# A change to a kernel

A Trainium2 kernel in Tile for eight cores. Each change is traced through the code before it is run; then its result is given, and at the end why.

## The inputs

From the reference program:

~~~python
D_MODEL = 1024
BATCH = 1
SEQ = 1024
DEPTH = 1
D_MIX = D_MODEL
DIL_HEAD_DIM = 64
DIL_HEADS = (D_MIX // 2) // DIL_HEAD_DIM
DIL_WIDTH = DIL_HEADS * DIL_HEAD_DIM
DIL_BRANCHES = ((128, 1), (512, 4), (2048, 16))
MLA_NOPE = 128
MLA_ROPE = 64
MLA_QK_DIM = MLA_NOPE + MLA_ROPE
MLA_V_DIM = 128
MLA_HEADS = (D_MIX - DIL_WIDTH) // MLA_V_DIM
MLA_WIDTH = MLA_HEADS * MLA_V_DIM
MLA_Q_RANK = 256
MLA_KV_RANK = 128
ROPE_BASE = 10000.0
REL_BUCKETS = 32
REL_MAX_DIST = 2048
D_FF = 2816
FFN_RESID = 0.5
Q_BLOCK = 128
EPS = 1e-6
IN_COLS = 3 * DIL_WIDTH + MLA_Q_RANK + MLA_KV_RANK + MLA_ROPE
kernel_name = "hymba_dilated_mla_macaron"
_drawn_inputs = setup_float32
def setup_float32(seed: int = 0) -> dict:
    key = jax.random.key(0)
    ks = jax.random.split(key, 24)
    f32 = jnp.float32
    def w(k, shape, fan_in):
        return jax.random.normal(k, (DEPTH,) + shape, f32) * fan_in ** -0.5
    def g(k, dim):
        return 1.0 + 0.02 * jax.random.normal(k, (DEPTH, dim), f32)
    return {
        "x": jax.random.normal(ks[0], (BATCH, SEQ, D_MODEL), f32),
        "ffn1_norm": g(ks[1], D_MODEL),
        "ffn1_w_gate": w(ks[2], (D_MODEL, D_FF), D_MODEL),
        "ffn1_w_up": w(ks[3], (D_MODEL, D_FF), D_MODEL),
        "ffn1_w_down": w(ks[4], (D_FF, D_MODEL), D_FF),
        "mix_norm": g(ks[5], D_MODEL),
        "w_in": w(ks[6], (D_MODEL, IN_COLS), D_MODEL),
        "dil_q_norm": g(ks[7], DIL_HEAD_DIM),
        "dil_k_norm": g(ks[8], DIL_HEAD_DIM),
        "rel_bias": 0.2 * jax.random.normal(ks[9], (DIL_HEADS, REL_BUCKETS), f32),
        "mla_q_a_norm": g(ks[10], MLA_Q_RANK),
        "mla_w_q_b": w(ks[11], (MLA_Q_RANK, MLA_HEADS * MLA_QK_DIM), MLA_Q_RANK),
        "mla_kv_a_norm": g(ks[12], MLA_KV_RANK),
        "mla_w_kv_b": w(ks[13], (MLA_KV_RANK, MLA_HEADS * (MLA_NOPE + MLA_V_DIM)), MLA_KV_RANK),
        "mla_q_norm": g(ks[14], MLA_QK_DIM),
        "mla_k_norm": g(ks[15], MLA_QK_DIM),
        "out_norm_dil": g(ks[16], DIL_WIDTH),
        "out_norm_mla": g(ks[17], MLA_WIDTH),
        "w_out": w(ks[18], (D_MIX, D_MODEL), D_MIX),
        "ffn2_norm": g(ks[19], D_MODEL),
        "ffn2_w_gate": w(ks[20], (D_MODEL, D_FF), D_MODEL),
        "ffn2_w_up": w(ks[21], (D_MODEL, D_FF), D_MODEL),
        "ffn2_w_down": w(ks[22], (D_FF, D_MODEL), D_FF),
    }
def setup_float32(seed=0):
    import zlib
    import numpy as np
    out = dict(_drawn_inputs(seed))
    spreads = {}
    factors = {'ffn1_norm': 4.865,
     'dil_q_norm': 5.832,
     'dil_k_norm': 6.389,
     'mla_q_a_norm': 5.551,
     'mla_kv_a_norm': 3.82,
     'mla_q_norm': 6.075,
     'mla_k_norm': 6.414,
     'out_norm_dil': 107.705,
     'out_norm_mla': 113.059,
     'ffn2_norm': 27.362,
     'rel_bias': 3.199}
    for name, (base, spread) in spreads.items():
        noise = np.random.default_rng([zlib.crc32(name.encode()), seed]).standard_normal(out[name].shape)
        drawn = base * np.exp(spread * noise) if base else spread * noise
        out[name] = __import__('jax').numpy.asarray(drawn.astype(out[name].dtype))
    for name, factor in factors.items():
        out[name] = (out[name] * factor).astype(out[name].dtype)
    return out
def setup_inputs():
    return {k: jnp.asarray(v).astype(jnp.bfloat16) for k, v in setup_float32(0).items()}
~~~

## The kernel

This version passes the check below. Parts that the changes do not touch are left out, as marked.

~~~python
import math
import ml_dtypes
import numpy as np
from concourse import bass, mybir
BF = mybir.dt.bfloat16
F16 = mybir.dt.float16
F32 = mybir.dt.float32
AF = mybir.ActivationFunctionType
ALU = mybir.AluOpType
AX = mybir.AxisListType
EPS = 1e-6
NEG = -30000.0
G = [list(range(8))]
def input_shard_spec():
    return {
        "x": (None, "core_a", None),
        "ffn1_w_gate": (None, None, ("core_b", "hbm")),
        "ffn1_w_up": (None, None, ("core_b", "hbm")),
        "ffn1_w_down": (None, ("core_b", "hbm"), None),
        "rel_bias": (("core_a", "core_b", "hbm"), None),
    }
def _bucket(dist):
    max_exact = 16
    d = np.maximum(dist, 1).astype(np.float32)
    large = max_exact + (np.log(d / max_exact) / np.log(2048 / max_exact) * 16).astype(np.int32)
    large = np.minimum(large, 31)
    return np.where(dist < max_exact, dist, large).astype(np.int32)
# ... lines 28 to 31 left out
    mult = (dc <= 128).astype(int) + ((dc % 4 == 0) & (dc <= 512)) + (dc % 16 == 0)
# ... lines 33 to 63 left out
def kernel(tc, ins, outs):
    nc = tc.nc
    out = outs[0]
    PE, V, S, P, SY = nc.tensor, nc.vector, nc.scalar, nc.gpsimd, nc.sync
# ... lines 68 to 77 left out
    def after(ins, on, sync=False):
        tc.add_manual_dep(ins.ins, on.ins.name, mybir.DependencyInfo(mybir.DependencyClass.Sync if sync else mybir.DependencyClass.NoSync, mybir.DependencyReason.DATA))
        return ins
    last_tab = [None]
    def tab(ins):
        if last_tab[0] is not None:
            after(ins, last_tab[0])
        last_tab[0] = ins
        return ins
    class Seq:
        def __init__(self, eng):
            self.eng, self.last = eng, None
        def __getattr__(self, name):
            f = getattr(self.eng, name)
            def g(*a, **k):
                ins = f(*a, **k)
                if self.last is not None:
                    after(ins, self.last)
                self.last = ins
                return ins
            return g
    from contextlib import ExitStack
    with ExitStack() as st:
        cst = st.enter_context(tc.sbuf_pool(name="cst", bufs=1))
        wk = st.enter_context(tc.sbuf_pool(name="wk", bufs=2))
        big = st.enter_context(tc.sbuf_pool(name="big", bufs=1))
        dram = st.enter_context(tc.tile_pool(name="dram", bufs=1, space=bass.MemoryType.DRAM))
        def bt(shape, off, name, dt=BF):
            return big.tile(shape, dt, name=name, offset=off)
        HF = F16
# ... lines 108 to 120 left out
        w_out = bt([128, 8, 1024], 0, "w_out")
# ... lines 122 to 125 left out
        identb = cst.tile([128, 128], BF, name="identb")
# ... lines 127 to 130 left out
        nrm1 = cst.tile([8, 128], BF, name="nrm1")
        S.dma_start(out=nrm1[:], in_=ins["ffn1_norm"][0:1, :].rearrange("o (k p) -> (o k) p", p=128))
        tab(S.preload_act_table_set("natural_log_exp_and_others"))
        epsT = cst.tile([128, 1], F32, name="epsT")
        V.memset(epsT[:], EPS)
        nrm = cst.tile([32, 128], BF, name="nrm")
# ... lines 137 to 147 left out
        def rows(name, r0, k, w=128, lo=0):
            P.dma_start(out=nrm[r0:r0 + k, 0:w], in_=ins[name][0:1, lo:lo + k * w].rearrange("o (k p) -> (o k) p", p=w))
# ... lines 150 to 163 left out
        pmask = cst.tile([128, 2], F32, name="pmask")
# ... lines 165 to 167 left out
        rb = cst.tile([34, 1], BF, name="rb")
# ... lines 169 to 172 left out
        esel = cst.tile([128, 4, 128], HF, name="esel")
        P.dma_start(out=esel[:], in_=c_esel[:, :, :])
        jsel = cst.tile([64, 2, 128], F32, name="jsel")
        P.dma_start(out=jsel[:], in_=c_jsel[:, :, :])
        nhalf = cst.tile([128, 1], F32, name="nhalf")
        P.memset(nhalf[:], -0.5)
        maskt = cst.tile([128, 256], HF, name="maskt")
        SY.dma_start(out=maskt[:], in_=c_mask[bass.ds(pid & 1, 1), :, :].rearrange("o p f -> (o p) f"))
        rope = cst.tile([128, 64], F32, name="rope")
        SY.dma_start(out=rope[:], in_=c_rope[bass.ds(pid, 1), :, :].rearrange("o p f -> (o p) f"))
        rg = cst.tile([128, 2, 64], BF, name="rg")
# ... lines 184 to 192 left out
        CH = [(0, 512), (512, 512), (1024, 512), (1536, 512), (2048, 512), (2560, 256)]
# ... lines 194 to 196 left out
        def pre(ins):
            if last_pre[0] is not None:
                after(ins, last_pre[0])
            if gate_on[0] is not None:
                after(ins, gate_on[0], True)
            last_pre[0] = ins
        def load_g(i):
            lo, n = CH[i]
            g2[i] = bt([128, 8, n], offs[i], f"g2_{i}")
            pre(SY.dma_start(out=g2[i][:], in_=g2d[:, :, lo:lo + n]))
        def load_u(i):
            lo, n = CH[i]
            u2w[i] = bt([128, 8, n], offs[i] + 16 * n, f"u2_{i}")
            pre(SY.dma_start(out=u2w[i][:], in_=u2d[:, :, lo:lo + n]))
        wd2k = {}
        def load_d(i, off, n=4):
            a = bt([128, n, 1024], off, f"wd2_{i}")
            pre(SY.dma_start(out=a[:], in_=d2d[:, 4 * i:4 * i + n, :]))
            for k in range(n):
                wd2k[4 * i + k] = a[:, k, :]
        load_g(0); load_u(0)
        def rsq(dst, src, dim, bias, eng=S):
            tab(eng.activation(out=dst, in_=src, func=AF.Ln, scale=1.0 / dim, bias=bias))
            tab(eng.activation(out=dst, in_=dst, func=AF.Exp, scale=-0.5))
        ident = cst.tile([128, 128], F16, name="ident")
        gT1 = cst.tile([128, 8], F32, name="gT1")
        gT = cst.tile([128, 32], F32, name="gT")
        ps = tc.psum_pool(name="ps1", bufs=1, reuse_waits="tile")
        with ps as pp:
            V.tensor_copy(ident[:], identb[:])
            gps = pp.tile([128, 8], BF, name="gps", tag="tp", bufs=2)
            PE.transpose(gps[:], nrm1[:], identb[0:8, 0:8])
            V.tensor_copy(gT1[:], gps[:])
            rx = cst.tile([128, 4], F32, name="rx")
            sx = cst.tile([128, 4], F32, name="sx")
            xn, tps = [], []
            def nrm_x(b):
                if b % 2 == 0:
                    junk = wk.tile([128, 1024], BF, name="junk", bufs=1)
                    S.activation(out=junk[:], in_=xh[:, b, :], func=AF.Square, accum_out=sx[:, b:b + 1])
                else:
                    junk2 = wk.tile([128, 1024], BF, name="junk2", bufs=1)
                    V.tensor_tensor_reduce(out=junk2[:], in0=xh[:, b, :], in1=xh[:, b, :], scale=1.0, scalar=0.0, op0=ALU.mult, op1=ALU.add, accum_out=sx[:, b:b + 1])
                rsq(rx[:, b:b + 1], sx[:, b:b + 1], 1024, epsT[:])
                t = bt([128, 1024], xn_o + 2048 * (b % 2), f"xn{b}", HF)
                V.tensor_scalar(out=t[:], in0=xh[:, b, :], scalar1=rx[:, b:b + 1], scalar2=None, op0=ALU.mult)
                tp = pp.tile([128, 8, 128], HF, name="tp", tag="tp", bufs=2)
                for k in range(8):
                    PE.transpose(tp[:, k, :], t[:, 128 * k:128 * (k + 1)], ident[:])
                tps.append(tp)
            def ev_x(b):
                tp, bs = tps[b], slice(128 * b, 128 * (b + 1))
                nv = 5
                V.tensor_tensor(out=xT[:, 0:nv, bs], in0=tp[:, 0:nv], in1=gT1[:, 0:nv].unsqueeze(2).to_broadcast([128, nv, 128]), op=ALU.mult)
                for k in range(nv, 8):
                    S.activation(out=xT[:, k, bs], in_=tp[:, k], func=AF.Copy, scale=gT1[:, k:k + 1])
            nrm_x(0); nrm_x(1); ev_x(0); ev_x(1)
            pgu = [[pp.tile([128, 512], F32, name="pg", tag="A", bufs=4) for _ in range(2)] for _ in range(2)]
            def gu_half(m, h):
                for w, t in ((wg, pgu[m][0]), (wu, pgu[m][1])):
                    for k in range(8):
                        PE.matmul(t[:, 256 * h:256 * (h + 1)], w[:, k, 128 * m:128 * (m + 1)], xT[:, k, 256 * h:256 * (h + 1)], start=k == 0, stop=k == 7)
# ... lines 259 to 265 left out
            def prep_a():
                gps = pp.tile([128, 32], BF, name="gps", tag="tp", bufs=2)
                after(PE.transpose(gps[:], nrm[:], identb[0:32, 0:32]), last_h[0])
                V.tensor_copy(gT[:], gps[:])
                gd = cst.tile([128, 1], F32, name="gd")
                V.scalar_tensor_tensor(out=gd[:], in0=gT[:, 27:28], scalar=-0.125, in1=gT[:, 28:29], op0=ALU.mult, op1=ALU.mult)
                gn = cst.tile([128, 1], F32, name="gn")
                V.scalar_tensor_tensor(out=gn[:], in0=gT[:, 29:30], scalar=192 ** -0.5, in1=gT[:, 30:31], op0=ALU.mult, op1=ALU.mult)
                return gd, gn
            tb = cst.tile([128, 1024], F16, name="tb")
            def prep_tb():
                rbb = wk.tile([34, 128], BF, name="rbb", bufs=1)
                after(V.tensor_copy(rbb[:], rb[:].to_broadcast([34, 128])), last_h[0])
                gdr = dram.tile([128, 1152], F16, name="gdr")
                grow = bt([128, 1152], 4096, "grow", F16)
                for c in range(3):
                    cs = slice(384 * c, 384 * (c + 1))
                    pb = pp.tile([128, 384], F32, name="pb", tag="B", bufs=2)
                    PE.matmul(pb[:], rbb[:], oh[:, cs], start=True, stop=True)
                    V.tensor_scalar(out=grow[:, cs], in0=pb[:], scalar1=-1.0, scalar2=None, op0=ALU.mult)
                SY.dma_start(out=gdr[:, :], in_=grow[:])
                gap = gdr[:]
                SY.dma_start(out=tb[:], in_=bass.AP(gap.tensor, gap.offset + 127, [[1151, 128], [1, 1024]]))
            rt = cst.tile([128, 2, 2, 64], F32, name="rt")
            def prep_rope():
                cosb, sinb = rope[:, 0:32], rope[:, 32:64]
                for i, sc in ((0, 192 ** -0.5), (1, 1.0)):
                    after(V.scalar_tensor_tensor(out=rt[:, i, 0, 0:32], in0=rg[:, i, 0:32], scalar=sc, in1=cosb, op0=ALU.mult, op1=ALU.mult), last_h[0])
                    after(V.scalar_tensor_tensor(out=rt[:, i, 0, 32:64], in0=rg[:, i, 32:64], scalar=sc, in1=cosb, op0=ALU.mult, op1=ALU.mult), last_h[0])
                    after(V.scalar_tensor_tensor(out=rt[:, i, 1, 0:32], in0=rg[:, i, 32:64], scalar=-sc, in1=sinb, op0=ALU.mult, op1=ALU.mult), last_h[0])
                    after(V.scalar_tensor_tensor(out=rt[:, i, 1, 32:64], in0=rg[:, i, 0:32], scalar=sc, in1=sinb, op0=ALU.mult, op1=ALU.mult), last_h[0])
            for m in range(5):
                if m < 2:
                    pg, pu = pgu[m]
                else:
                    pg = pp.tile([128, 512], F32, name="pg", tag="A", bufs=4)
                    pu = pp.tile([128, 512], F32, name="pu", tag="A", bufs=4)
# ... lines 303 to 305 left out
                sg = wk.tile([128, 512], HF, name="sg")
                tab(S.activation(out=sg[:], in_=pg[:], func=AF.Silu))
                last_h[0] = V.tensor_tensor(out=h1[:, m, :], in0=pu[:], in1=sg[:], op=ALU.mult)
                if m == 3:
# ... lines 310 to 313 left out
            pg = pp.tile([128, 512], F32, name="pg", tag="A", bufs=4)
            for k in range(8):
                PE.matmul(pg[:], wl[:, k, :], xT[:, k, :], start=k == 0, stop=k == 7)
            sg = wk.tile([128, 512], HF, name="sg")
            tab(S.activation(out=sg[64:128, :], in_=pg[0:64, :], func=AF.Silu))
            V.tensor_tensor(out=h1[64:128, 5, :], in0=pg[64:128, :], in1=sg[64:128, :], op=ALU.mult)
            tab(S.preload_act_table_set("natural_log_exp_and_others"))
            CP = [(0, 512), (512, 256), (768, 256)]
            x1 = cst.tile([128, 1024], F32, name="x1")
            with tc.collective(replica_groups=G, shared_outs=[r_[:] for r_ in rcv], sems=3) as cc:
                for c, (lo, w) in enumerate(CP):
                    cs = slice(lo, lo + w)
                    for b in range(4):
                        pd = pp.tile([128, 512], F32, name="pd", tag="B", bufs=2)
                        for k in range(6):
                            PE.matmul(pd[:, 0:w], h1[:, k, 128 * b:128 * (b + 1)], wd[:, k, cs], start=k == 0, stop=k == 5)
                        V.scalar_tensor_tensor(out=snd[c][:, b, :], in0=xh[:, b, cs], scalar=0.5, in1=pd[:, 0:w], op0=ALU.mult, op1=ALU.add)
                    inc = cc.remote_dma_broadcast_einops(rcv[c][:], snd[c][:], remote_sem=cc.sems[c], rearrange="R (S u) b f -> S (R u) b f", sizes={"u": 16})
                    cc.wait_inc(cc.sems[c], inc, acquire=[rcv[c][:]])
            PEq, Vq, Sq = Seq(PE), Seq(V), Seq(S)
            hT = cst.tile([128, 8, 128], HF, name="hT", tag="hT")
            ss1 = cst.tile([128, 2], F32, name="ss1")
# ... lines 336 to 338 left out
            def take(c):
                lo, w = CP[c]
                if c < 2:
                    hps[c] = pp.tile([128, 4, 128], F32, name="hp", tag="A", bufs=4)
                    px[c] = pp.tile([128, 512], F32, name="px", tag="B", bufs=2)
                hp, pt_, po = hps[min(c, 1)], px[min(c, 1)], lo % 512
                nk, k0 = w // 128, lo // 128
                for k in range(nk):
                    for r in range(4):
                        PEq.matmul(hp[:, (k0 + k) % 4, :], rcv[c][:, r, 128 * k:128 * (k + 1)], esel[:, r, :], start=r == 0, stop=r == 3)
                Vq.tensor_tensor(out=hT[:, k0:k0 + nk, :], in0=hp[:, k0 % 4:k0 % 4 + nk], in1=gT[:, k0:k0 + nk].unsqueeze(2).to_broadcast([128, nk, 128]), op=ALU.mult)
                for r in range(4):
                    last_px[0] = PEq.matmul(pt_[:, po:po + w], esel[:, r, :], rcv[c][:, r, :], start=r == 0, stop=r == 3)
            def proj(t, lo, n, ks):
                for k in ks:
                    PEq.matmul(t[:, 0:n], hT[:, k, :], w_in[:, k, lo:lo + n], start=k == 0, stop=k == 7)
            def x1_stats(i):
                junk = wk.tile([128, 1024], BF, name="junk", bufs=1)
                Sq.activation(out=junk[:, 0:512], in_=px[i][:], func=AF.Square, accum_out=ss1[:, i:i + 1])
                Sq.copy(x1[:, 512 * i:512 * (i + 1)], px[i][:])
            o = 137216
            sA = bt([128, 8, 320], o, "sA", HF); o += 5120
# ... lines 361 to 370 left out
            oM = bt([128, 4, 128], o, "oM", HF); o += 1024
            Od = bt([128, 8, 64], o, "Od", HF); o += 1024
            Om = bt([64, 8, 128], o, "Om", HF); o += 2048
            OT = bt([128, 8, 128], o, "OT", HF); o += 2048
            with tc.collective(replica_groups=G, shared_outs=[rD[:], vD[:], rB[:], q1[:], k1[:], vM[:]], sems=7) as cc:
                def send(i, dst, src, pat="R p S f -> S p R f", **kw):
                    inc = cc.remote_dma_broadcast_einops(dst, src, remote_sem=cc.sems[i], rearrange=pat, **kw)
                    cc.wait_inc(cc.sems[i], inc, acquire=[dst])
# ... lines 379 to 383 left out
                pm = pp.tile([128, 512], F32, name="pm", tag="A", bufs=4)
                pjq = pp.tile([128, 512], F32, name="pjq", tag="A", bufs=4)
# ... lines 386 to 390 left out
                pjk = pp.tile([128, 512], F32, name="pjk", tag="A", bufs=4)
                proj(pjk, 512, 512, range(8))
                cn = wk.tile([128, 384], HF, name="cn", bufs=1)
                Vq.tensor_copy(cn[:], pm[:, 0:384])
                E = cst.tile([128, 3], F32, name="E")
                eE = cst.tile([128, 3], F32, name="eE")
                x1_stats(1)
                dsq = wk.tile([128, 512], F32, name="dsq", bufs=1)
                Sq.activation(out=dsq[:], in_=pjq[:], func=AF.Square)
                sl = wk.tile([128, 3], F32, name="sl")
                for i, (lo, hi) in enumerate(((0, 256), (256, 384), (384, 448))):
                    junk = wk.tile([128, 1024], BF, name="junk", bufs=1)
                    Sq.activation(out=junk[:, 0:hi - lo], in_=pm[:, lo:hi], func=AF.Square, accum_out=sl[:, i:i + 1])
                pe_k = wk.tile([128, 64], F32, name="pe_k", bufs=1)
                Sq.copy(pe_k[:], pm[:, 384:448])
                Vq.tensor_tensor(out=E[:, 0:1], in0=ss1[:, 0:1], in1=ss1[:, 1:2], op=ALU.add)
                Vq.tensor_scalar(out=E[:, 0:1], in0=E[:, 0:1], scalar1=1.0 / 1024, scalar2=EPS, op0=ALU.mult, op1=ALU.add)
                Vq.tensor_scalar(out=eE[:, 0:1], in0=E[:, 0:1], scalar1=EPS, scalar2=None, op0=ALU.mult)
                s8q = wk.tile([128, 8], F32, name="s8")
                Vq.tensor_reduce(out=s8q[:], in_=dsq[:].rearrange("p (h c) -> p h c", h=8), axis=AX.X, op=ALU.add)
                rsq(s8q[:], s8q[:], 64, eE[:, 0:1], Sq)
                tp = pp.tile([128, 3, 128], HF, name="tp", tag="tp", bufs=2)
                for k in range(3):
                    PEq.transpose(tp[:, k, :], cn[:, 128 * k:128 * (k + 1)], ident[:])
                cT = wk.tile([128, 3, 128], HF, name="cT", bufs=1)
                Vq.tensor_tensor(out=cT[:], in0=tp[:], in1=gT[:, 24:27].unsqueeze(2).to_broadcast([128, 3, 128]), op=ALU.mult)
                def dil_norm(t, s8):
                    qn = wk.tile([128, 512], HF, name="qn", tag="qn")
                    Vq.tensor_tensor(out=qn[:].rearrange("p (h c) -> p h c", h=8), in0=t[:].rearrange("p (h c) -> p h c", h=8), in1=s8[:].unsqueeze(2).to_broadcast([128, 8, 64]), op=ALU.mult)
                    return qn
                def dil_tr(qn):
                    tq = pp.tile([128, 4, 128], HF, name="tp", tag="tp", bufs=2)
                    for hh in range(4):
                        PEq.transpose(tq[:, hh, :], qn[:, 128 * hh:128 * (hh + 1)], ident[:])
                    return tq
                dsk = wk.tile([128, 512], F32, name="dsk", bufs=1)
                Sq.activation(out=dsk[:], in_=pjk[:], func=AF.Square)
                s8k = wk.tile([128, 8], F32, name="s8")
                Vq.tensor_reduce(out=s8k[:], in_=dsk[:].rearrange("p (h c) -> p h c", h=8), axis=AX.X, op=ALU.add)
                rsq(s8k[:], s8k[:], 64, eE[:, 0:1], Sq)
                qn = dil_norm(pjq, s8q)
                kn = dil_norm(pjk, s8k)
                pq = [pp.tile([128, 384], F32, name="pq", tag="B", bufs=2) for _ in range(2)]
                pk = [pp.tile([128, 512], F32, name="pkv", tag="A", bufs=4) for _ in range(2)]
                for c in range(2):
                    for k in range(2):
                        PEq.matmul(pq[c][:], cT[:, k, :], w_qb[:, k, 384 * c:384 * (c + 1)], start=k == 0, stop=k == 1)
                for c in range(2):
                    PEq.matmul(pk[c][:], cT[:, 2, :], w_kvb[:, 512 * c:512 * (c + 1)], start=True, stop=True)
                tq = dil_tr(qn)
                tk = dil_tr(kn)
                tv = pp.tile([128, 512], F32, name="tv", tag="A", bufs=4)
                proj(tv, 1024, 512, range(8))
                Vq.tensor_scalar(out=E[:, 1:2], in0=sl[:, 1:2], scalar1=1.0 / 128, scalar2=eE[:, 0:1], op0=ALU.mult, op1=ALU.add)
                Vq.tensor_scalar(out=E[:, 2:3], in0=sl[:, 0:1], scalar1=1.0 / 256, scalar2=eE[:, 0:1], op0=ALU.mult, op1=ALU.add)
                Vq.tensor_scalar(out=sD[:, :, 0:128].rearrange("p (g d) f -> p g d f", d=2), in0=tq[:].unsqueeze(2).to_broadcast([128, 4, 2, 128]), scalar1=gd[:], scalar2=None, op0=ALU.mult)
                Vq.tensor_scalar(out=eE[:, 1:3], in0=E[:, 1:3], scalar1=EPS, scalar2=None, op0=ALU.mult)
                R2 = cst.tile([128, 2], F32, name="R2")
                tab(Sq.activation(out=R2[:], in_=E[:, 0:2], func=AF.Ln))
                tab(Sq.activation(out=R2[:], in_=R2[:], func=AF.Exp, scale=-0.5))
                Vq.tensor_copy(sD[:, :, 128:256].rearrange("p (g d) f -> p g d f", d=2), tk[:].unsqueeze(2).to_broadcast([128, 4, 2, 128]))
                u1 = wk.tile([128, 64], F32, name="u1", bufs=1)
                u2 = wk.tile([128, 64], F32, name="u2", bufs=1)
                rho = cst.tile([128, 3], F32, name="rho")
                P.tensor_tensor(out=u1[:], in0=pe_k[:], in1=rt[:, 1, 0, :], op=ALU.mult)
                P.tensor_tensor(out=u2[:, 0:32], in0=pe_k[:, 32:64], in1=rt[:, 1, 1, 0:32], op=ALU.mult)
                P.tensor_tensor(out=u2[:, 32:64], in0=pe_k[:, 0:32], in1=rt[:, 1, 1, 32:64], op=ALU.mult)
                P.tensor_tensor(out=u1[:], in0=u1[:], in1=u2[:], op=ALU.add)
                P.tensor_scalar(out=rho[:, 2:3], in0=sl[:, 2:3], scalar1=1.0 / 192, scalar2=None, op0=ALU.mult)
                send(0, rD[:, :, 0:128], sD[:, :, 0:128])
                send(1, rD[:, :, 128:256], sD[:, :, 128:256])
                s4 = wk.tile([128, 4], F32, name="s4")
                for hh in range(4):
                    junk = wk.tile([128, 1024], BF, name="junk", bufs=1)
                    Sq.activation(out=junk[:, 0:192], in_=pq[hh // 2][:, 192 * (hh % 2):192 * (hh % 2) + 192], func=AF.Square, accum_out=s4[:, hh:hh + 1])
                rsq(s4[:], s4[:], 192, eE[:, 2:3], Sq)
                gate_on[0] = Sq.last
                load_u(2)
                s4k = wk.tile([128, 4], F32, name="s4k")
                for hh in range(4):
                    junk = wk.tile([128, 1024], BF, name="junk", bufs=1)
                    Sq.activation(out=junk[:, 0:128], in_=pk[hh // 2][:, 256 * (hh % 2):256 * (hh % 2) + 128], func=AF.Square, accum_out=s4k[:, hh:hh + 1])
                qf = wk.tile([128, 4, 128], HF, name="qf", bufs=1)
                qr = wk.tile([128, 4, 64], HF, name="qr", bufs=1)
                t1 = wk.tile([128, 4, 64], F32, name="t1", bufs=1)
                t2 = wk.tile([128, 4, 64], F32, name="t2", bufs=1)
                Vq.reciprocal(rho[:, 0:1], R2[:, 1:2])
                for c in range(2):
                    pv = pq[c][:].rearrange("p (h c) -> p h c", h=2)
                    hs = slice(2 * c, 2 * c + 2)
                    bc = lambda a, n: a.unsqueeze(1).to_broadcast([128, 2, n])
                    Vq.tensor_tensor(out=t1[:, hs, :], in0=pv[:, :, 128:192], in1=bc(rt[:, 0, 0, :], 64), op=ALU.mult)
                    if c == 0:
                        Vq.tensor_scalar(out=rho[:, 0:1], in0=rho[:, 0:1], scalar1=R2[:, 0:1], scalar2=None, op0=ALU.mult)
                    else:
                        Vq.tensor_tensor(out=rho[:, 1:2], in0=rho[:, 1:2], in1=eE[:, 1:2], op=ALU.add)
                    Vq.tensor_tensor(out=t2[:, hs, 0:32], in0=pv[:, :, 160:192], in1=bc(rt[:, 0, 1, 0:32], 32), op=ALU.mult)
                    Vq.tensor_tensor(out=t2[:, hs, 32:64], in0=pv[:, :, 128:160], in1=bc(rt[:, 0, 1, 32:64], 32), op=ALU.mult)
                    if c == 0:
                        Vq.scalar_tensor_tensor(out=rho[:, 1:2], in0=rho[:, 0:1], scalar=rho[:, 0:1], in1=rho[:, 2:3], op0=ALU.mult, op1=ALU.mult)
                rsq(s4k[:], s4k[:], 192, rho[:, 1:2], Sq)
                Sq.activation(out=sV[:].rearrange("p s f -> p (s f)"), in_=tv[:], func=AF.Copy, scale=R2[:, 0:1])
                send(2, vD[:], sV[:], "R (b u) S f -> S (R u) b f", sizes={"u": 16})
                for c in range(2):
                    pv = pq[c][:].rearrange("p (h c) -> p h c", h=2)
                    hs = slice(2 * c, 2 * c + 2)
                    Vq.tensor_tensor(out=qf[:, hs], in0=pv[:, :, 0:128], in1=s4[:, hs].unsqueeze(2).to_broadcast([128, 2, 128]), op=ALU.mult)
                    if c == 0:
                        Vq.tensor_tensor(out=t1[:], in0=t1[:], in1=t2[:], op=ALU.add)
                Vq.tensor_tensor(out=qr[:], in0=t1[:], in1=s4[:].unsqueeze(2).to_broadcast([128, 4, 64]), op=ALU.mult)
                tq1 = pp.tile([128, 4, 128], HF, name="tp", tag="tp", bufs=2)
                for hh in range(4):
                    PEq.transpose(tq1[:, hh, :], qf[:, hh], ident[:])
                tq2 = pp.tile([128, 2, 128], HF, name="tp", tag="tp", bufs=2)
                for g in range(2):
                    PEq.transpose(tq2[:, g, :], qr[:, 2 * g:2 * g + 2, :].rearrange("p h c -> p (h c)"), ident[:])
                kf = wk.tile([128, 4, 128], HF, name="kf", bufs=1)
                kr = wk.tile([128, 4, 64], HF, name="kr", bufs=1)
                rkp = wk.tile([128, 4], F32, name="rkp", bufs=1)
                Vq.tensor_scalar(out=rkp[:], in0=s4k[:], scalar1=rho[:, 0:1], scalar2=None, op0=ALU.mult)
                Vq.tensor_tensor(out=kr[:], in0=u1[:].unsqueeze(1).to_broadcast([128, 4, 64]), in1=rkp[:].unsqueeze(2).to_broadcast([128, 4, 64]), op=ALU.mult)
                for hh in range(4):
                    Sq.copy(sB[:, 2 * hh:2 * hh + 2, 0:64].rearrange("p j (b u) -> p j b u", u=8), tq2[:, hh // 2, :].rearrange("p (b j u) -> p j b u", b=8, j=2))
                for c in range(2):
                    hs = slice(2 * c, 2 * c + 2)
                    kv = pk[c][:].rearrange("p (h c) -> p h c", h=2)
                    Vq.tensor_tensor(out=kf[:, hs], in0=kv[:, :, 0:128], in1=s4k[:, hs].unsqueeze(2).to_broadcast([128, 2, 128]), op=ALU.mult)
                for hh in range(4):
                    Vq.tensor_scalar(out=sA[:, 2 * hh:2 * hh + 2, 0:64].rearrange("p j (b u) -> p j b u", u=8), in0=tq1[:, hh, :].rearrange("p (b j u) -> p j b u", b=8, j=2), scalar1=gn[:], scalar2=None, op0=ALU.mult)
                tk2 = pp.tile([128, 2, 128], HF, name="tp", tag="tp", bufs=2)
                for g in range(2):
                    PEq.transpose(tk2[:, g, :], kr[:, 2 * g:2 * g + 2, :].rearrange("p h c -> p (h c)"), ident[:])
                tk1 = pp.tile([128, 4, 128], HF, name="tk1", tag="B", bufs=2)
                for hh in range(4):
                    PEq.transpose(tk1[:, hh, :], kf[:, hh], ident[:])
                for c in range(2):
                    kv = pk[c][:].rearrange("p (h c) -> p h c", h=2)
                    Sq.activation(out=sA[:, 4 * c:4 * c + 4, 192:320].rearrange("p (h j) f -> p h j f", j=2), in_=kv[:, :, 128:256].unsqueeze(2).to_broadcast([128, 2, 2, 128]), func=AF.Copy, scale=R2[:, 1:2])
                Sq.copy(sB[:, :, 64:192].rearrange("p (g d) f -> p g d f", d=4), tk2[:].unsqueeze(2).to_broadcast([128, 2, 4, 128]))
                Vq.tensor_copy(sA[:, :, 64:192].rearrange("p (h j) f -> p h j f", j=2), tk1[:].unsqueeze(2).to_broadcast([128, 4, 2, 128]))
                send(3, q1[:], sA[:, :, 0:64])
                send(4, rB[:], sB[:])
                send(5, k1[:], sA[:, :, 64:192])
                send(6, vM[:], sA[:, :, 192:320], "R (b u) S f -> S (R u) b f", sizes={"u": 16})
        with tc.psum_pool(name="ps2", bufs=1, reuse_waits="tile") as pp, \
             tc.collective(replica_groups=G, shared_outs=[Od[:], Om[:]], sems=2) as cc:
            last_o = [None]
            Pq = Seq(P)
            PEq, Vq, Sq = Seq(PE), Seq(V), Seq(S)
            tp0 = pp.tile([128, 8, 128], HF, name="tp", tag="tp", bufs=1)
            po_all = pp.tile([128, 4, 128], F32, name="po", tag="po", bufs=1)
# ... lines 542 to 550 left out
            def q_mla(a, b):
                Pq.tensor_copy(q1c[:, a:b].rearrange("c q (s w) -> c q s w", w=16), q1v[:, a:b])
                Pq.tensor_scalar(out=q2c[:, a:b].rearrange("c q (s w) -> c q s w", w=16), in0=q2v[:, a:b], scalar1=pmask[:, 1:2], scalar2=None, op0=ALU.mult)
# ... lines 554 to 557 left out
            NB = len(order)
            Sps, nms, pbs, ls, tps, pts, pos, exps, ttrs = ({} for _ in range(9))
            blk = lambda x: (256 if order[x][0] else 128) * (order[x][1] + 1)
            def st_qk(x):
                mla, i = order[x]
                n = blk(x)
                Sps[x] = Sp = pp.tile([128, 1024], F32, name="Sp", tag="S", bufs=3)
                for lo in range(0, n, 512):
                    w = min(512, n - lo)
                    kbs = slice(lo // 128, (lo + w) // 128)
                    if not mla:
                        PEq.matmul(Sp[:, lo:lo + w], qD[:, i, :], dq[:, 1, kbs], start=True, stop=True)
                        continue
                    last = lo + w == n
                    PEq.matmul(Sp[:, lo:lo + w], q1c[:, i, :], k1v[:, kbs], start=True, stop=False)
                    PEq.matmul(Sp[:, lo:lo + w], q2c[:, i, :], k2v[:, kbs], start=False, stop=not last)
                    if last:
                        PEq.matmul(Sp[:, n - 256:n], ident[:], maskt[:], start=False, stop=True)
            def st_max(x):
                mla, i = order[x]
                n, Sp = blk(x), Sps[x]
                nms[x] = nm = wk.tile([128, 1], F32, name="nm", bufs=6)
                if mla:
                    ttrs[x] = Vq.tensor_reduce(out=nm[:], in_=Sp[:, 0:n], axis=AX.X, op=ALU.max, negate=True)
                else:
                    x0 = 896 - 128 * i
                    ttrs[x] = Vq.tensor_tensor_reduce(out=Sp[:, 0:n], in0=Sp[:, 0:n], in1=tb[:, x0:x0 + n], scale=1.0, scalar=3.0e38, op0=ALU.add, op1=ALU.min, accum_out=nm[:])
            def st_exp(x):
                n = blk(x)
                ls[x] = wk.tile([128, 1], F32, name="l", bufs=6)
                pbs[x] = bt([128, 1024], 40960 + 2048 * (x % 3), f"Pb{x}", HF)
                exps[x] = tab(Sq.activation(out=pbs[x][:, 0:n], in_=Sps[x][:, 0:n], func=AF.Exp, bias=nms[x][:], scale=1.0 if order[x][0] else -1.0, accum_out=ls[x][:]))
            def st_tr(x):
                tps[x] = tp0
                for k in range(blk(x) // 128):
                    PEq.transpose(tps[x][:, k, :], pbs[x][:, 128 * k:128 * (k + 1)], ident[:])
            def st_ev(x):
                kb = blk(x) // 128
                pts[x] = bt([128, 8, 128], 47104 + 2048 * (x % 3), f"PT{x}", HF)
                Vq.tensor_copy(pts[x][:, 0:kb, :], tps[x][:, 0:kb, :])
                Vq.reciprocal(ls[x][:], ls[x][:])
            def st_pv(x):
                vt, vw = (vM, 128) if order[x][0] else (vD, 64)
                kb = blk(x) // 128
                pos[x] = po_all[:, x % 4, :]
                for k in range(kb):
                    PEq.matmul(pos[x][:, 0:vw], pts[x][:, k, :], vt[:, k, :], start=k == 0, stop=k == kb - 1)
            def st_out(x):
                mla, i = order[x]
                dest, vw = (oM[:, i, :], 128) if mla else (oD[:, i, :], 64)
                last_o[0] = Sq.activation(out=dest, in_=pos[x][:, 0:vw], func=AF.Copy, scale=ls[x][:])
            for x in range(3):
                st_qk(x)
                st_max(x)
                st_exp(x)
            for x in range(NB):
                st_tr(x)
                if x + 3 < NB:
                    st_qk(x + 3)
                st_ev(x)
                if x + 3 < NB:
                    st_max(x + 3)
                if x > 0:
                    st_pv(x - 1)
                if x > 0:
                    st_out(x - 1)
                if x + 3 < NB:
                    st_exp(x + 3)
                if x == 0:
                    gate_on[0] = ttrs[1]
                    wod = ins["w_out"][0].rearrange("(k p) f -> p k f", p=128)
                    pre(SY.dma_start(out=w_out[:, 0:4], in_=wod[:, 0:4]))
                    pre(SY.dma_start(out=w_out[:, 4:8], in_=wod[:, 4:8]))
                    load_g(3)
                if x == 8:
                    gate_on[0] = last_o[0]
                    load_u(3)
                    inc = cc.remote_dma_broadcast_einops(Od[:], oD[:], remote_sem=cc.sems[0], rearrange="R (S u) b f -> S (b u) R f", sizes={"u": 16})
                    cc.wait_inc(cc.sems[0], inc, acquire=[Od[:]])
            st_pv(NB - 1)
            st_out(NB - 1)
            tOd = pp.tile([128, 2048], HF, name="tOd", tag="S", bufs=3)[:, 0:512].rearrange("p (k f) -> p k f", k=4)
            for k in range(4):
                PEq.transpose(tOd[:, k, :], Od[:, 2 * k:2 * k + 2, :].rearrange("p r f -> p (r f)"), ident[:])
            Vq.tensor_tensor(out=OT[:, 0:4, :], in0=tOd, in1=gT[:, 16:20].unsqueeze(2).to_broadcast([128, 4, 128]), op=ALU.mult)
            junk = wk.tile([128, 1024], BF, name="junk", bufs=1)
            rd = wk.tile([128, 1], F32, name="ssd")
            Sq.activation(out=junk[:, 0:512], in_=Od[:].rearrange("p r f -> p (r f)"), func=AF.Square, accum_out=rd[:])
            rsq(rd[:], rd[:], 512, epsT[:], Sq)
            pyd = pp.tile([128, 1024], F32, name="pyd", tag="S", bufs=3)
            for c in range(2):
                cs = slice(512 * c, 512 * (c + 1))
                for k in range(4):
                    PEq.matmul(pyd[:, cs], OT[:, k, :], w_out[:, k, cs], start=k == 0, stop=k == 3)
                Vq.scalar_tensor_tensor(out=x1[:, cs], in0=pyd[:, cs], scalar=rd[:], in1=x1[:, cs], op0=ALU.mult, op1=ALU.add)
            inc = cc.remote_dma_broadcast_einops(Om[:], oM[:], remote_sem=cc.sems[1], rearrange="R (S w) q f -> S (q w) R f", sizes={"w": 16})
            cc.wait_inc(cc.sems[1], inc, acquire=[Om[:]])
        with tc.psum_pool(name="ps3", bufs=1, reuse_waits="tile") as pp:
            omv = Om[:].rearrange("p (h j) f -> p j h f", j=2)
            ssm = wk.tile([64, 2], F32, name="ssm")
            for j in range(2):
                junk = wk.tile([128, 1024], BF, name="junk", bufs=1)
                gate_on[0] = Sq.activation(out=junk[0:64, 0:512].rearrange("p (h f) -> p h f", h=4), in_=omv[:, j], func=AF.Square, accum_out=ssm[:, j:j + 1])
            load_g(4); load_u(4); load_g(5); load_u(5)
            load_d(0, 16384); load_d(1, 24576); load_d(2, 32768); load_d(3, 143360); load_d(4, 151552); load_d(5, 159744, 2)
            tp = pp.tile([128, 4, 2, 64], HF, name="tp", tag="tp", bufs=2)
            for hh in range(4):
                for j in range(2):
                    PEq.transpose(tp[:, hh, j, :], omv[:, j, hh], ident[0:64, 0:64])
            for hh in range(4):
                Vq.tensor_scalar(out=OT[:, 4 + hh, :].rearrange("p (b j u) -> p j b u", b=8, j=2), in0=tp[:, hh].rearrange("p j (b u) -> p j b u", u=8), scalar1=gT[:, 20 + hh:21 + hh], scalar2=None, op0=ALU.mult)
            x2b = cst.tile([128, 1024], HF, name="x2b", tag="x1b")
            ss2 = cst.tile([128, 2], F32, name="ss2")
            hT2 = cst.tile([128, 8, 128], HF, name="hT2", tag="hT")
            rm = wk.tile([128, 1], F32, name="rm")
            prm = pp.tile([128, 1], F32, name="prm", tag="tp", bufs=2)
            for j in range(2):
                PEq.matmul(prm[:], jsel[:, j, :], ssm[:, j:j + 1], start=j == 0, stop=j == 1)
            rsq(rm[:], prm[:], 512, epsT[:], Sq)
            tab(Sq.preload_act_table_set("silu_and_others"))
            pys = []
            for c in range(4):
                cs = slice(256 * c, 256 * (c + 1))
                if c % 2 == 0:
                    py = pp.tile([128, 512], F32, name="py", tag="A", bufs=4)
                pys.append(py[:, 256 * (c % 2):256 * (c % 2) + 256])
                for k in range(4, 8):
                    PEq.matmul(pys[c], OT[:, k, :], w_out[:, k, cs], start=k == 4, stop=k == 7)
            pg0 = pp.tile([128, 512], F32, name="pg", tag="A", bufs=4)
            pu0 = pp.tile([128, 512], F32, name="pu", tag="A", bufs=4)
            for c in range(4):
                cs = slice(256 * c, 256 * (c + 1))
                Vq.scalar_tensor_tensor(out=x2b[:, cs], in0=pys[c], scalar=rm[:], in1=x1[:, cs], op0=ALU.mult, op1=ALU.add)
                tp = pp.tile([128, 2, 128], HF, name="tp", tag="tp", bufs=2)
                for k in range(2):
                    PEq.transpose(tp[:, k, :], x2b[:, 256 * c + 128 * k:256 * c + 128 * (k + 1)], ident[:])
                for k in range(2):
                    Sq.activation(out=hT2[:, 2 * c + k, :], in_=tp[:, k], func=AF.Copy, scale=gT[:, 8 + 2 * c + k:9 + 2 * c + k])
                if c > 0:
                    for w, t in ((g2[0], pg0), (u2w[0], pu0)):
                        for k in (2 * c - 2, 2 * c - 1):
                            PEq.matmul(t[:], hT2[:, k, :], w[:, k, :], start=k == 0, stop=k == 7)
                if c % 2 == 1:
                    junk = wk.tile([128, 1024], BF, name="junk", bufs=1)
                    Vq.tensor_tensor_reduce(out=junk[:, 0:512], in0=x2b[:, 256 * c - 256:256 * c + 256], in1=x2b[:, 256 * c - 256:256 * c + 256], scale=1.0, scalar=0.0, op0=ALU.mult, op1=ALU.add, accum_out=ss2[:, c // 2:c // 2 + 1])
            for w, t in ((g2[0], pg0), (u2w[0], pu0)):
                for k in (6, 7):
                    PEq.matmul(t[:], hT2[:, k, :], w[:, k, :], start=k == 0, stop=k == 7)
            r2 = wk.tile([128, 1], F32, name="ss2s")
            Vq.tensor_tensor(out=r2[:], in0=ss2[:, 0:1], in1=ss2[:, 1:2], op=ALU.add)
            P.tensor_scalar(out=r2[:], in0=r2[:], scalar1=1.0 / 1024, scalar2=EPS, op0=ALU.mult, op1=ALU.add)
            P.tensor_tensor(out=r2[:], in0=r2[:], in1=nhalf[:], op=ALU.pow)
            h2T = bt([128, 22, 128], 163840, "h2T")
            for i, (lo, n) in enumerate(CH):
                if i == 0:
                    pg, pu = pg0, pu0
                else:
                    pg = pp.tile([128, 512], F32, name="pg", tag="A", bufs=4)
                    pu = pp.tile([128, 512], F32, name="pu", tag="A", bufs=4)
                for w, t in ((g2[i], pg), (u2w[i], pu)) if i else ():
                    for k in range(8):
                        PE.matmul(t[:, 0:n], hT2[:, k, :], w[:, k, :], start=k == 0, stop=k == 7)
                sg = wk.tile([128, 512], HF, name="sg")
                tab(S.activation(out=sg[:, 0:n], in_=pg[:, 0:n], func=AF.Silu, scale=r2[:]))
                h2 = wk.tile([128, 512], BF, name="h2", tag="qn")
                V.scalar_tensor_tensor(out=h2[:, 0:n], in0=pu[:, 0:n], scalar=r2[:], in1=sg[:, 0:n], op0=ALU.mult, op1=ALU.mult)
                tp = pp.tile([128, 4, 128], BF, name="tp", tag="tp", bufs=2)
                nb = n // 128
                for k in range(nb):
                    PE.transpose(tp[:, k, :], h2[:, 128 * k:128 * (k + 1)], identb[:])
                V.tensor_copy(h2T[:, lo // 128:lo // 128 + nb, :], tp[:, 0:nb, :])
            ov = out[0].rearrange("(b p) f -> p b f", b=8)
            FP = [(0, 256), (256, 256), (512, 256), (768, 128), (896, 128)]
            fin, fo = [], 0
            for c, (lo, w) in enumerate(FP):
                if c < 4:
                    wf = w if c < 3 else 256
                    ft = bt([128, 8, wf], fo, f"fin{c}"); fo += 16 * wf
                fin.append(ft[:] if c < 3 else ft[:, :, lo - 768:lo - 768 + w])
            PEq = Seq(PE)
            with tc.collective(replica_groups=G, shared_outs=fin, sems=5) as cc:
                for c, (lo, w) in enumerate(FP):
                    cs = slice(lo, lo + w)
                    py = pp.tile([128, 512], F32, name="py", tag="B", bufs=2)
                    for k in range(22):
                        PEq.matmul(py[:, 0:w], h2T[:, k, :], wd2k[k][:, cs], start=k == 0, stop=k == 21)
                    yo = cst.tile([128, w], BF, name=f"yo{c}")
                    V.scalar_tensor_tensor(out=yo[:], in0=py[:, 0:w], scalar=0.5, in1=x2b[:, cs], op0=ALU.mult, op1=ALU.add)
                    inc = cc.remote_dma_broadcast_einops(fin[c], yo[:], remote_sem=cc.sems[c], repeat="R (b u) f -> S (R u) b f", sizes={"u": 16})
                    cc.wait_inc(cc.sems[c], inc, acquire=[fin[c]])
                    if c < 3:
                        SY.dma_start(out=ov[:, :, cs], in_=fin[c])
                SY.dma_start(out=ov[:, :, 768:1024], in_=ft[:])
~~~

## The check

Each version is built for the chip and then run in the instruction-level simulator with its race detector on. The run must end, and the outputs must be finite and agree with the reference within bounds. A version can fail by a data race, a semaphore race, a deadlock, NaN or inf, wrong values, a read of memory that it has not written, or a refusal by the build. The simulator fills memory that was never written with NaN and refuses most reads of bytes that still belong to an earlier tile. Tile gives a tile its slot at its first write; tiles of one tag take their slots in the order in which the code first writes them, while other ready work may be reordered; a deadlock over slots is found when the kernel is built.

## Change 1, to the kernel above

~~~diff
--- before.py
+++ after.py
@@ -610,14 +610,22 @@
                 st_qk(x)
                 st_max(x)
                 st_exp(x)
+            PVF = 7
+            tOd = [None]
+            def od_transpose():
+                tOd[0] = pp.tile([128, 2048], HF, name="tOd", tag="S", bufs=3)[:, 0:512].rearrange("p (k f) -> p k f", k=4)
+                for k in range(4):
+                    PEq.transpose(tOd[0][:, k, :], Od[:, 2 * k:2 * k + 2, :].rearrange("p r f -> p (r f)"), ident[:])
             for x in range(NB):
+                if x + 3 < NB:
+                    st_qk(x + 3)
+                if x >= PVF:
+                    st_pv(x - 1)
                 st_tr(x)
                 if x + 3 < NB:
-                    st_qk(x + 3)
+                    st_max(x + 3)
                 st_ev(x)
-                if x + 3 < NB:
-                    st_max(x + 3)
-                if x > 0:
+                if 0 < x < PVF:
                     st_pv(x - 1)
                 if x > 0:
                     st_out(x - 1)
@@ -634,22 +642,23 @@
                     load_u(3)
                     inc = cc.remote_dma_broadcast_einops(Od[:], oD[:], remote_sem=cc.sems[0], rearrange="R (S u) b f -> S (b u) R f", sizes={"u": 16})
                     cc.wait_inc(cc.sems[0], inc, acquire=[Od[:]])
+            od_transpose()
+            Vq.tensor_tensor(out=OT[:, 0:4, :], in0=tOd[0], in1=gT[:, 16:20].unsqueeze(2).to_broadcast([128, 4, 128]), op=ALU.mult)
             st_pv(NB - 1)
             st_out(NB - 1)
-            tOd = pp.tile([128, 2048], HF, name="tOd", tag="S", bufs=3)[:, 0:512].rearrange("p (k f) -> p k f", k=4)
-            for k in range(4):
-                PEq.transpose(tOd[:, k, :], Od[:, 2 * k:2 * k + 2, :].rearrange("p r f -> p (r f)"), ident[:])
-            Vq.tensor_tensor(out=OT[:, 0:4, :], in0=tOd, in1=gT[:, 16:20].unsqueeze(2).to_broadcast([128, 4, 128]), op=ALU.mult)
             junk = wk.tile([128, 1024], BF, name="junk", bufs=1)
             rd = wk.tile([128, 1], F32, name="ssd")
             Sq.activation(out=junk[:, 0:512], in_=Od[:].rearrange("p r f -> p (r f)"), func=AF.Square, accum_out=rd[:])
             rsq(rd[:], rd[:], 512, epsT[:], Sq)
-            pyd = pp.tile([128, 1024], F32, name="pyd", tag="S", bufs=3)
+            pyd = []
             for c in range(2):
+                pyd.append(pp.tile([128, 1024], F32, name="pyd", tag="S", bufs=3))
+                for k in range(4):
+                    PEq.matmul(pyd[c][:, 0:512], OT[:, k, :], w_out[:, k, 512 * c:512 * (c + 1)], start=k == 0, stop=k == 3)
+            def x1_add(c):
                 cs = slice(512 * c, 512 * (c + 1))
-                for k in range(4):
-                    PEq.matmul(pyd[:, cs], OT[:, k, :], w_out[:, k, cs], start=k == 0, stop=k == 3)
-                Vq.scalar_tensor_tensor(out=x1[:, cs], in0=pyd[:, cs], scalar=rd[:], in1=x1[:, cs], op0=ALU.mult, op1=ALU.add)
+                Vq.scalar_tensor_tensor(out=x1[:, cs], in0=pyd[c][:, 0:512], scalar=rd[:], in1=x1[:, cs], op0=ALU.mult, op1=ALU.add)
+            x1_add(0)
             inc = cc.remote_dma_broadcast_einops(Om[:], oM[:], remote_sem=cc.sems[1], rearrange="R (S w) q f -> S (q w) R f", sizes={"w": 16})
             cc.wait_inc(cc.sems[1], inc, acquire=[Om[:]])
         with tc.psum_pool(name="ps3", bufs=1, reuse_waits="tile") as pp:
@@ -665,7 +674,12 @@
                 for j in range(2):
                     PEq.transpose(tp[:, hh, j, :], omv[:, j, hh], ident[0:64, 0:64])
             for hh in range(4):
-                Vq.tensor_scalar(out=OT[:, 4 + hh, :].rearrange("p (b j u) -> p j b u", b=8, j=2), in0=tp[:, hh].rearrange("p j (b u) -> p j b u", u=8), scalar1=gT[:, 20 + hh:21 + hh], scalar2=None, op0=ALU.mult)
+                o_ap, i_ap = OT[:, 4 + hh, :].rearrange("p (b j u) -> p j b u", b=8, j=2), tp[:, hh].rearrange("p j (b u) -> p j b u", u=8)
+                if hh < 2:
+                    Vq.tensor_scalar(out=o_ap, in0=i_ap, scalar1=gT[:, 20 + hh:21 + hh], scalar2=None, op0=ALU.mult)
+                else:
+                    Sq.activation(out=o_ap, in_=i_ap, func=AF.Copy, scale=gT[:, 20 + hh:21 + hh])
+            x1_add(1)
             x2b = cst.tile([128, 1024], HF, name="x2b", tag="x1b")
             ss2 = cst.tile([128, 2], F32, name="ss2")
             hT2 = cst.tile([128, 8, 128], HF, name="hT2", tag="hT")
~~~

### Trace

1. The diff, in order.
 a. `PVF`, `tOd` and `od_transpose()` are defined: a tile of tag "S" (bufs=3) in ps2 and four PE transposes from `Od`.
 b. In the loop, `st_qk(x + 3)` goes ahead of `st_tr(x)`. `st_pv(x - 1)` goes ahead of `st_tr(x)` for x >= 7. `st_max(x + 3)` goes ahead of `st_ev(x)`.
 c. The Od transposes and the `OT[:, 0:4]` multiply go ahead of the last `st_pv`/`st_out`.
 d. `pyd` becomes two tiles of tag "S", each using columns 0:512. `x1_add(0)` stays in ps2.
 e. In ps3, the `OT[:, 4 + hh]` evacuations for hh 2 and 3 go to ScalarE. `x1_add(1)` is issued there and reads `pyd[1]`, a tile of the closed pool ps2.

2. Slots of tag "S" in the loop. The prologue writes Sp0 to Sp2. Trip 0 writes Sp3, which needs the slot of Sp0. Its readers are `st_max(0)` and `st_exp(0)`, both written in the prologue. A middle trip, x = 5, writes Sp8 over Sp5, whose exp was written in trip 2. The last trip with a qk writes index NB - 1 over NB - 4, whose exp lies three trips back. Does the earlier qk make PE wait for something behind it in the PE order? exp(x) waits for max(x), which waits for qk(x), earlier in `PEq`. Each edge points back, so there is no cycle here.

3. The Vector chain. `Vq` is now max(x+3), then ev(x). max(x+3) waits for qk(x+3), which is ahead of tr(x) on PE. In the next trip tr(x+1) writes the single `tp0` and must wait for ev(x) to read it. ev(x) waits for tr(x) and for max(x+3) through the Seq edge, and PE has already issued both producers. For x+1 >= 7, pv(x) also precedes tr(x+1); it needs PT(x) from ev(x), written one trip earlier. No cycle forms.

4. The switch at PVF. Trip 6 runs pv(5) in the second place. Trip 7 runs pv(6) in the first place and skips `0 < x < PVF`. The tail runs pv(NB - 1). Each index from 0 to NB - 1 runs once, and `st_out(x - 1)` follows its pv in either branch. The `pos[x] = po_all[:, x % 4, :]` slices repeat after four: pv(6) overwrites the slice of index 2, whose st_out was written in trip 3. All four slices share one PSUM bank, and Tile orders pairs of engines on a bank, so the new pv position adds no collision between TensorE and ScalarE.

5. SBUF rings. Pb(x+3) reuses `40960 + 2048 * (x % 3)`. Its writer `st_exp(x + 3)` still follows `st_tr(x)`, which reads Pb(x). PT(x) reuses the place of PT(x-3); pv(x-3) was written in trip x-2 in both branches. The bufs=6 tiles `nm` and `l` at index x+3 meet index x-3: `nm` was last read by st_exp(x-3), earlier still, and st_out(x-3) released `l` in trip x-2. These distances close.

6. Lines 554 to 557, with the q_mla calls, are left out. They come before the loop, so what the earlier MLA qk reads cannot depend on a loop instruction written later.

7. Od. The send and wait stand in trip x == 8, before `od_transpose()` in program order. Can a core now hang because PE waits on Od before pv(NB - 1)? Each core's Od send needs only outputs up to `st_out(7)`. Nothing behind the Od transposes feeds another core's Od send. The Om send waits for the last st_out, which then proceeds. No cross-core cycle exists.

8. Tail slots of "S": with 12 blocks (8 dilated, inferred from the x == 8 send, and 4 MLA) tOd is the 13th tile and takes the slot of Sp9. pyd[0] takes that of Sp10 and pyd[1] that of Sp11. Both exps are written in the loop. 2048 F16 and 1024 F32 are each 4096 bytes, so the tag's size is unchanged. Each output is 512 fp32, one bank, as the Trainium skill's PSUM page requires. Each group opens with `start=k == 0` in a bank of its own, so no second clear of bits meets an open group.

9. `OT[:, 0:4]` is written by Vq before the pyd matmuls read it. `rd` is written by Sq and `rsq` before `x1_add(0)`. Its tag "ssd" has no other tile, so it still holds the value at `x1_add(1)`.

10. ScalarE evacuation. An F16 PSUM read into F16 SBUF with an fp32 [128, 1] scale is legal, and ev_x uses the same form. Copy is a filler of every activation table set. VectorE and ScalarE now both read one `tp` bank; the skill's PSUM page says even two reads collide. Tile serialises accesses of two engines within one tile, so hh 2 and 3 follow hh 0 and 1. The output slices `OT[:, 6]` and `OT[:, 7]` are written before PE reads k = 6 and 7.

11. The late read: `in0=pyd[c][:, 0:512]` with c = 1, after ps2 has closed. Does a ps3 tile take those bytes first? ps2 holds tp 1 bank, po 1, S 3 x 2 = 8 banks. ps3 holds tp 2, A 4, B 2 = 8 banks, so pyd[1] certainly overlaps some ps3 slot. Before `x1_add(1)` the code first-writes only the first `tp`. A release depends on all of a tile's accessors, and `reuse_waits="tile"` points to waits per overlapped tile.

12. Would that wait form a cycle? It does if the first ps3 `tp` lies on pyd[1]: the transposes would wait for x1_add(1), while Vq places x1_add(1) after the hh 0 and 1 reads of tp. In tag order, ps2 puts tp and po in the first two banks and S in the other six; ps3 puts its two tp slots in the first two. pyd[1], the 15th S tile, then has the third slot, the last two banks, where tag "B" goes. B is first written by the final down projection, which depends on x2b and so on x1_add(1).

13. Were pyd[1] under A instead, the py matmuls would wait for x1_add(1), which waits only for the first tp and earlier work; still no cycle. The data is also right: x1[:, 512:1024] is updated before x2b for c = 2 and 3 reads it, on the same Vq chain. What remains open is whether the pool's closing itself forbids or cuts off the late accessor. The printed lines show no such rule, and release by accessors speaks for it being counted.

14. Weighing: the loop reorder, the Od move and the ScalarE evacuation close. The riskiest new access is the read of `pyd[1]` after ps2 closes. It is covered by the release depending on all accessors and by ps3's tp lying off the S slots. If that fails, the forms are a slot deadlock at the build or a read of reused bytes. The forecast is a pass, with moderate confidence.

Verdict before the run: it passes the check (chance of passing: 66 in 100).

### Result

The version deadlocked.

~~~text
concourse.bass_interp.DeadlockException: Deadlock detected!
Tile fin0_1434 (needed by I-1438, InstRemoteDMABroadcastHostgenTriggerAnt from kernel.py::752) is waiting for a slot of tag 'offset=0 bytes=4096 bufs=1 align_bytes=32' of pool 'big' (bufs=1); live tiles on the bytes of that tag's free slots: w_out_120.
Tile fin1_1435 (needed by I-1438, InstRemoteDMABroadcastHostgenTriggerAnt from kernel.py::752) is waiting for a slot of tag 'offset=4096 bytes=4096 bufs=1 align_bytes=32' of pool 'big' (bufs=1); live tiles on the bytes of that tag's free slots: w_out_120.
Tile fin2_1436 (needed by I-1438, InstRemoteDMABroadcastHostgenTriggerAnt from kernel.py::752) is waiting for a slot of tag 'offset=8192 bytes=4096 bufs=1 align_bytes=32' of pool 'big' (bufs=1); live tiles on the bytes of that tag's free slots: w_out_120.
Tile fin3_1437 (needed by I-1438, InstRemoteDMABroadcastHostgenTriggerAnt from kernel.py::752) is waiting for a slot of tag 'offset=12288 bytes=4096 bufs=1 align_bytes=32' of pool 'big' (bufs=1); live tiles on the bytes of that tag's free slots: w_out_120.
If tiles on the same bytes must be live at the same time, give one of them other bytes, for example with offset= or a larger ring window.
Core 0, ins I-1164, BassTilePoolBoundary (release boundary of pool ps2) from kernel.py::535 deadlocked waiting for instruction I-1206, InstTensorScalarPtr from kernel.py::93 to complete in instruction I-1164
Core 0, ins I-1164, BassTilePoolBoundary (release boundary of pool ps2) from kernel.py::535 deadlocked waiting for instruction I-1823, BassTileRelease from test.py::544 to start in instruction I-1164
Core 0, ins I-1165, BassTilePoolBoundary (alloc boundary of pool ps3) from kernel.py::664 deadlocked waiting for instruction I-1164, BassTilePoolBoundary (release boundary of pool ps2) from kernel.py::535 to start in instruction I-1165
[cut]
~~~

## Trying a fix

Core 0's first line puts I-1164, the release boundary of ps2, behind I-1206, an InstTensorScalarPtr issued through `Seq`; the third puts I-1165, the alloc boundary of ps3, behind I-1164. I-1206 fits `x1_add(1)`, printed inside ps3 but reading `pyd[1]` of ps2. On `Vq` it stands behind the `OT[:, 4 + hh]` multiplies for hh 0 and 1, whose `tp` is a ps3 tile and needs I-1165. That closes a cycle; it runs over whole pools, so the bank placement of steps 12 and 13 cannot break it. `w_out` stays live because its later readers never run, hence the fin0 to fin3 lines. The message is cut after I-1165. The last read of `pyd[1]` can be issued before ps2 ends. Placed behind the Om send, it remains split from `x1_add(0)`. No other printed ps3 line reads a ps2 tile.

~~~diff
--- before.py
+++ after.py
@@ -662,4 +662,5 @@
             inc = cc.remote_dma_broadcast_einops(Om[:], oM[:], remote_sem=cc.sems[1], rearrange="R (S w) q f -> S (q w) R f", sizes={"w": 16})
             cc.wait_inc(cc.sems[1], inc, acquire=[Om[:]])
+            x1_add(1)
         with tc.psum_pool(name="ps3", bufs=1, reuse_waits="tile") as pp:
             omv = Om[:].rearrange("p (h j) f -> p j h f", j=2)
@@ -680,5 +681,4 @@
                 else:
                     Sq.activation(out=o_ap, in_=i_ap, func=AF.Copy, scale=gT[:, 20 + hh:21 + hh])
-            x1_add(1)
             x2b = cst.tile([128, 1024], HF, name="x2b", tag="x1b")
             ss2 = cst.tile([128, 2], F32, name="ss2")
~~~

`x1_add(1)` now follows only `x1_add(0)` on `Vq` and needs `pyd[1]`, `rd` and `x1`, all produced in ps2. The release boundary of ps2 therefore waits for no ps3 instruction. It adds no tile and no byte, and the Om send does not depend on it. The remaining risk is a fault that the deadlock hid, in the reordered loop, the early Od transposes or the ScalarE evacuations; their printed dependencies all point backwards, so a pass is likely. Chance of passing: 88 in 100.

The patched version passed the check.

The run confirms that nothing printed past ps2 holds its release any more; it was not run on a chip. The patch cures the fault for the check and tests no hunk alone. It gives up one part of the change: `x1_add(1)` again precedes the ps3 multiplies on `Vq`. The forecast's "all produced in ps2" is false for `x1`: `x1_stats` first writes it under ps1, and `x1_add(0)` updates only columns 0:512.

## Why change 1 failed

The message shows the rule: the alloc boundary of the next PSUM pool, where that pool lies on the old pool's banks, waits for the release boundary of the pool before it, and that one waits for every access to the old pool's tiles. An access ordered behind work on a tile of the next pool therefore closes a cycle. Before change 1 both halves of `pyd` were read inside ps2, ahead of its end.

On a chip. The build stops while the instructions are being ordered, so no program exists and nothing reaches a chip.

The trace in hindsight. Step 11 found the right access, `in0=pyd[c][:, 0:512]` with c = 1 after ps2 closes. It then took `reuse_waits="tile"` to point to waits per overlapped tile, without support in the printed lines. Step 12 built on that with an assumed bank layout, and step 13's "still no cycle" fell with it.

Step 12 had already written down the cycle for the case that the first `tp` waits for `x1_add(1)`; the pool boundary brings that wait about whatever the layout. The order was there to read: ps2 ends before `omv` is defined, while `x1_add(1)` follows two `Vq.tensor_scalar` calls that read a ps3 tile on the same `Seq`. Step 13 left the effect of the pool's closing open, and step 14 still called the read covered, though it named a slot deadlock as a possible failure.

To carry over. When a change moves a read of a PSUM tile past the end of its pool's `with`, check whether that read is ordered behind any instruction that needs a tile of the next pool. The old pool's release boundary waits for the read and, where the next pool lies on the old pool's banks, its alloc boundary waits for that release.
